# A change to a kernel

A Trainium2 kernel in Tile for eight cores. Each change is traced through the code before it is run; then its result is given, and at the end why.

## The inputs

From the reference program:

~~~python
D_MODEL = 1024
BATCH = 1
SEQ = 512
DEPTH = 1
CHUNK = 64
Q_BLOCK = 128
GLA_HEADS = 4
GLA_DK = 64
GLA_DV = 128
GLA_LOWRANK = 16
GLA_TAU = 16.0
FOX_HEADS = 8
FOX_HD = 64
D_FF = 2816
CONV_W = 3
EPS = 1e-6
GLA_WIDTH = GLA_HEADS * GLA_DV
FOX_WIDTH = FOX_HEADS * FOX_HD
IN_SPLITS = (GLA_HEADS * GLA_DK, GLA_HEADS * GLA_DK, GLA_WIDTH, GLA_WIDTH, GLA_LOWRANK,
             FOX_WIDTH, FOX_WIDTH, FOX_WIDTH, FOX_HEADS, D_MODEL, D_MODEL)
IN_COLS = sum(IN_SPLITS)
IN_OFFSETS = tuple(int(v) for v in np.cumsum(IN_SPLITS)[:-1])
kernel_name = 'hybrid_gla_fox_convffn_block'
_drawn_inputs = setup_float32
def setup_float32(seed: int = 0) -> dict:
    key = jax.random.key(0)
    ks = jax.random.split(key, 20)
    L = DEPTH
    nrm = jax.random.normal
    return {
        'x': nrm(ks[0], (BATCH, SEQ, D_MODEL), jnp.float32),
        'norm_mix_g': 1.0 + 0.02 * nrm(ks[1], (L, D_MODEL), jnp.float32),
        'w_in': nrm(ks[2], (L, D_MODEL, IN_COLS), jnp.float32) * D_MODEL ** -0.5,
        'gla_alpha_w2': nrm(ks[3], (L, GLA_LOWRANK, GLA_HEADS * GLA_DK), jnp.float32) * GLA_LOWRANK ** -0.5,
        'gla_alpha_b': 0.1 * nrm(ks[4], (L, GLA_HEADS * GLA_DK), jnp.float32),
        'gla_out_norm_g': 1.0 + 0.02 * nrm(ks[5], (L, GLA_WIDTH), jnp.float32),
        'fox_forget_b': 3.0 + nrm(ks[6], (L, FOX_HEADS), jnp.float32),
        'fox_q_norm_g': 1.0 + 0.02 * nrm(ks[7], (L, FOX_HD), jnp.float32),
        'fox_k_norm_g': 1.0 + 0.02 * nrm(ks[8], (L, FOX_HD), jnp.float32),
        'gate_b': 0.1 * nrm(ks[9], (L, 2, D_MODEL), jnp.float32),
        'w_gla_branch': nrm(ks[10], (L, GLA_WIDTH, D_MODEL), jnp.float32) * GLA_WIDTH ** -0.5,
        'w_fox_branch': nrm(ks[11], (L, FOX_WIDTH, D_MODEL), jnp.float32) * FOX_WIDTH ** -0.5,
        'w_out': nrm(ks[12], (L, D_MODEL, D_MODEL), jnp.float32) * D_MODEL ** -0.5,
        'norm_ffn_g': 1.0 + 0.02 * nrm(ks[13], (L, D_MODEL), jnp.float32),
        'w_up': nrm(ks[14], (L, D_MODEL, 2 * D_FF), jnp.float32) * D_MODEL ** -0.5,
        'conv_w': nrm(ks[15], (L, CONV_W, D_FF), jnp.float32) * CONV_W ** -0.5,
        'conv_b': 0.02 * nrm(ks[16], (L, D_FF), jnp.float32),
        'w_down': nrm(ks[17], (L, D_FF, D_MODEL), jnp.float32) * D_FF ** -0.5,
        'norm_final_g': 1.0 + 0.02 * nrm(ks[18], (D_MODEL,), jnp.float32),
    }
def setup_float32(seed=0):
    import zlib
    import numpy as np
    out = dict(_drawn_inputs(seed))
    spreads = {}
    factors = {'norm_mix_g': 3.38,
     'gla_alpha_b': 3.805,
     'gla_out_norm_g': 8.0,
     'fox_q_norm_g': 8.0,
     'fox_k_norm_g': 8.0,
     'gate_b': 3.737,
     'norm_ffn_g': 11.284,
     'conv_b': 16.702,
     'norm_final_g': 8.444}
    for name, (base, spread) in spreads.items():
        noise = np.random.default_rng([zlib.crc32(name.encode()), seed]).standard_normal(out[name].shape)
        drawn = base * np.exp(spread * noise) if base else spread * noise
        out[name] = __import__('jax').numpy.asarray(drawn.astype(out[name].dtype))
    for name, factor in factors.items():
        out[name] = (out[name] * factor).astype(out[name].dtype)
    return out
def setup_inputs():
    return {k: jnp.asarray(v).astype(jnp.bfloat16) for k, v in setup_float32(0).items()}
~~~

## The kernel

This version passes the check below.

~~~python
import numpy as np
from concourse import bass, mybir
from concourse.masks import make_identity
FP = mybir.dt.float32
BF = mybir.dt.bfloat16
U8 = mybir.dt.uint8
AF = mybir.ActivationFunctionType
ALU = mybir.AluOpType
GROUPS = [list(range(8))]
ALL8 = ("core_a", "core_b", "hbm")
PAIRS = ("core_a", "core_b")
EPS = 1e-6
FT = (128, 128, 96)
def input_shard_spec():
    return {
        "gla_alpha_w2": (None, None, PAIRS),
        "gla_alpha_b": (None, PAIRS),
        "gla_out_norm_g": (None, PAIRS),
        "fox_forget_b": (None, ALL8),
        "gate_b": (None, None, ALL8),
        "conv_w": (None, None, ALL8),
        "conv_b": (None, ALL8),
    }
def kernel(tc, ins, outs):
    nc = tc.nc
    out = outs[0]
    with (
        tc.sbuf_pool(name="sb", bufs=1) as sb,
        tc.psum_pool(name="ps", bufs=8) as pp,
    ):
        def T(name, shape, dt=BF):
            return sb.tile(shape, dt, name=name)
        def F32(cols=512, parts=128):
            t = sb.tile([128, 512], FP, name="f32", tag="f32", bufs=9)
            return t[:parts, 0:cols]
        def PS(shape=(128, 512), dt=FP):
            return pp.tile(list(shape), dt, name="bank", tag="bank")
        evgate = T("evgate", [128, 8, 2, 64])
        evg = T("evg", [128, 8, 64])
        evf = T("evf", [128, 8, 64])
        evh = T("evh", [128, 8, 8, 64])
        evu = [T(f"evu{i}", [128, 8, 64]) for i in range(3)]
        fin = T("fin", [128, 8, 512])
        nc.scalar.preload_act_table_set("natural_log_exp_and_others")
        x = ins["x"]
        xt = [T(f"xt{t}", [128, 1024]) for t in range(4)]
        for t in range(4):
            nc.sync.dma_start(out=xt[t][:], in_=x[0, t * 128:(t + 1) * 128, :])
        pid = nc.sync.partition_id()
        hp = pid // 2
        wi = ins["w_in"][0].rearrange("(k p) c -> p k c", p=128)
        def wload(dst, off, n):
            nc.sync.dma_start(out=dst, in_=wi[:, :, bass.ds(off, n)])
        wtm = T("wtm", [128, 8, 209])
        wgqk = T("wgqk", [128, 8, 128])
        wfqk = T("wfqk", [128, 8, 128])
        wgr = T("wgr", [128, 8, 128])
        wgt = T("wgt", [128, 8, 2, 128])
        nc.sync.dma_start(out=wtm[:, :, 0:16], in_=wi[:, :, 1536:1552])
        wload(wtm[:, :, 16:17], pid + 3088, 1)
        wload(wtm[:, :, 81:209], hp * 128 + 512, 128)
        wload(wtm[:, :, 17:81], pid * 64 + 2576, 64)
        wload(wgqk[:, :, 0:64], hp * 64, 64)
        wload(wgqk[:, :, 64:128], hp * 64 + 256, 64)
        wload(wfqk[:, :, 0:64], pid * 64 + 1552, 64)
        wload(wfqk[:, :, 64:128], pid * 64 + 2064, 64)
        w2d = T("w2d", [16, 128])
        for h in range(2):
            nc.sync.dma_start(out=w2d[:, h * 64:(h + 1) * 64], in_=ins["gla_alpha_w2"][0])
        wload(wgr[:], hp * 128 + 1024, 128)
        wload(wgt[:, :, 0, :], pid * 128 + 3096, 128)
        wload(wgt[:, :, 1, :], pid * 128 + 4120, 128)
        xsl = T("xsl", [64, 1024])
        nc.sync.dma_start(out=xsl[:], in_=x[0, bass.ds(pid * 64, 64), :])
        wgb = T("wgb", [128, 4, 1024])
        nc.sync.dma_start(out=wgb[:], in_=ins["w_gla_branch"][0].rearrange("(k p) c -> p k c", p=128))
        wfb = T("wfb", [128, 4, 1024])
        nc.sync.dma_start(out=wfb[:], in_=ins["w_fox_branch"][0].rearrange("(k p) c -> p k c", p=128))
        wo = T("wo", [128, 8, 1024])
        nc.sync.dma_start(out=wo[:], in_=ins["w_out"][0].rearrange("(k p) c -> p k c", p=128))
        wu = T("wu", [128, 8, 2, 352])
        wuv = ins["w_up"][0].rearrange("(k p) c -> p k c", p=128)
        nc.sync.dma_start(out=wu[:, :, 0, :], in_=wuv[:, :, bass.ds(pid * 352, 352)])
        nc.sync.dma_start(out=wu[:, :, 1, :], in_=wuv[:, :, bass.ds(pid * 352 + 2816, 352)])
        wd = T("wd", [128, 3, 8, 1024])
        wdv = ins["w_down"][0].rearrange("(r f) c -> f r c", r=8)
        for i in range(3):
            for h in range(2):
                nc.sync.dma_start(out=wd[:FT[i], i, 4 * h:4 * h + 4, :], in_=wdv[i * 128:i * 128 + FT[i], 4 * h:4 * h + 4, :])
        cb = T("cb", [128, 48])
        nc.gpsimd.memset(cb[:], 0.0)
        g = nc.gpsimd.dma_start
        cols = lambda a: a.rearrange("o (k p) -> p (o k)", p=128)
        g(out=cb[:, 0:8], in_=cols(ins["norm_mix_g"]))
        for h in range(2):
            g(out=cb[h * 64:(h + 1) * 64, 27:28], in_=ins["gla_alpha_b"].rearrange("o p -> p o"))
        g(out=cb[:, 29:30], in_=ins["fox_forget_b"].partition_broadcast(128) if False else ins["fox_forget_b"][0:1, :].to_broadcast([128, 1]))
        g(out=cb[0:64, 28:29], in_=ins["fox_q_norm_g"].rearrange("o p -> p o"))
        g(out=cb[64:128, 28:29], in_=ins["fox_k_norm_g"].rearrange("o p -> p o"))
        g(out=cb[:, 24:25], in_=ins["gla_out_norm_g"].rearrange("o p -> p o"))
        g(out=cb[:, 25:27], in_=ins["gate_b"][0].rearrange("g p -> p g"))
        g(out=cb[:, 8:16], in_=cols(ins["norm_ffn_g"]))
        for i in range(3):
            g(out=cb[:FT[i], 30 + 3 * i:33 + 3 * i], in_=ins["conv_w"][0, :, i * 128:i * 128 + FT[i]].rearrange("j p -> p j"))
            g(out=cb[:FT[i], 39 + i:40 + i], in_=ins["conv_b"][:, i * 128:i * 128 + FT[i]].rearrange("o p -> p o"))
        g(out=cb[:, 16:24], in_=ins["norm_final_g"].rearrange("(k p) -> p k", p=128))
        cf = T("cf", [128, 48], FP)
        nc.vector.tensor_copy(cf[:], cb[:])
        nc.vector.tensor_scalar(cf[0:64, 28:29], cf[0:64, 28:29], 0.125, None, op0=ALU.mult)
        nc.vector.tensor_scalar(cf[:, 25:27], cf[:, 25:27], -1.0, None, op0=ALU.mult)
        par = np.zeros((2, 128, 1), np.float32)
        par[0, 0:64] = 1.0
        par[1, 64:128] = 1.0
        ptab = nc.inline_tensor(par, name="parity")
        pmask = T("pmask", [128, 1], FP)
        nc.sync.dma_start(out=pmask[:], in_=ptab[bass.ds(pid % 2, 1), :, :].rearrange("o p f -> (o p) f"))
        ident = T("ident", [128, 128])
        make_identity(nc, ident[:])
        ones = T("ones", [128, 128])
        nc.gpsimd.memset(ones[:], 1.0)
        blk2 = T("blk2", [128, 128])
        nc.gpsimd.memset(blk2[:], 0.0)
        nc.gpsimd.memset(blk2[0:64, 0:64], 1.0)
        nc.gpsimd.memset(blk2[64:128, 64:128], 1.0)
        uo = T("uo", [128, 512])
        nc.gpsimd.memset(uo[:], 1.0)
        nc.gpsimd.affine_select(uo[:, 0:128], uo[:, 0:128], [[1, 128]], ALU.is_ge, 0.0, base=0, channel_multiplier=-1)
        tri = T("tri", [128, 128])
        nc.gpsimd.memset(tri[:], 0.0)
        nc.gpsimd.affine_select(tri[:], tri[:], [[-1, 128]], ALU.is_ge, -1e30, base=0, channel_multiplier=1)
        gmf = T("gmf", [128, 128])
        nc.gpsimd.affine_select(gmf[:], blk2[:], [[1, 128]], ALU.is_ge, 0.0, base=0, channel_multiplier=-1)
        gm = T("gm", [128, 4, 128], U8)
        for j in range(4):
            nc.gpsimd.tensor_copy(gm[:, j, :], gmf[:])
        m01 = T("m01", [128, 512], FP)
        nc.gpsimd.memset(m01[:], 1.0)
        nc.gpsimd.memset(m01[:].rearrange("p (n l) -> p n l", l=64)[:, :, 0:1], 0.0)
        pc = T("pc", [128, 4], FP)
        nc.gpsimd.memset(pc[:, 0:1], EPS)
        nc.gpsimd.memset(pc[0:64, 1:2], 1.0 / 16)
        nc.gpsimd.memset(pc[64:128, 1:2], -1.0 / 16)
        nc.gpsimd.memset(pc[0:64, 2:3], float(np.log(0.125)))
        nc.gpsimd.memset(pc[64:128, 2:3], 0.0)
        epsc = pc[:, 0:1]
        scb = T("scb", [128, 4, 128])
        nc.gpsimd.memset(scb[:], 0.0)
        sendf = T("sendf", [128, 512])
        act = nc.scalar.activation
        vec = nc.vector
        mm = nc.tensor.matmul
        def rsqrt_mean(dst, src, n, tmp):
            act(tmp, src, AF.Ln, bias=pc[0:dst.shape[0], 0:1], scale=1.0 / n)
            act(dst, tmp, AF.Exp, scale=-0.5)
        hT = T("hT", [128, 8, 512])
        junk = T("junk", [128, 1024])
        hn = xt
        st = T("st", [128, 16], FP)
        tmps = []
        for t in range(4):
            act(junk[:], xt[t][:], AF.Square, accum_out=st[:, t:t + 1])
            rsqrt_mean(st[:, 8 + t:9 + t], st[:, t:t + 1], 1024, st[:, 4 + t:5 + t])
            vec.tensor_scalar(hn[t][:], xt[t][:], st[:, 8 + t:9 + t], None, op0=ALU.mult)
            pt = PS([128, 8, 128], BF)
            for k in range(8):
                nc.tensor.transpose(pt[:, k, :], hn[t][:, k * 128:(k + 1) * 128], ident[:])
            vec.tensor_tensor(hT[:, :, t * 128:(t + 1) * 128], pt[:], cf[:, 0:8].unsqueeze(2).to_broadcast([128, 8, 128]), op=ALU.mult)
        tm = T("tm", [128, 4, 209])
        vd = T("vd", [128, 4, 2, 64])
        ffc = T("ffc", [128, 4], FP)
        for t in range(4):
            p = PS([128, 209])
            for k in range(8):
                mm(p[:], lhsT=hT[:, k, t * 128:(t + 1) * 128], rhs=wtm[:, k, :], start=(k == 0), stop=(k == 7))
            act(tm[:, t, 0:209], p[:], AF.Copy)
            vec.tensor_copy(vd[:, t], p[:, 17:81].unsqueeze(1).to_broadcast([128, 2, 64]))
            vec.tensor_scalar(ffc[:, t:t + 1], p[:, 16:17], cf[:, 29:30], None, op0=ALU.add)
        def proj(w):
            p = PS()
            for k in range(8):
                mm(p[:], lhsT=w[:, k, :], rhs=hT[:, k, :], start=(k == 0), stop=(k == 7))
            return p
        glrT = T("glrT", [16, 512])
        pg = PS([16, 512], BF)
        for t in range(4):
            nc.tensor.transpose(pg[:, t * 128:(t + 1) * 128], tm[:, t, 0:16], ident[:])
        vec.tensor_copy(glrT[:], pg[:])
        pa = PS()
        mm(pa[:], lhsT=w2d[:], rhs=glrT[:], start=True, stop=True)
        ga = F32()
        gb = F32()
        gc = F32()
        ab = cf[:, 27:28]
        act(ga[:], pa[:], AF.Abs, bias=ab)
        vec.tensor_scalar(gb[:], pa[:], ab, 0.0, op0=ALU.add, op1=ALU.min)
        act(ga[:], ga[:], AF.Exp, scale=-1.0)
        act(ga[:], ga[:], AF.Ln, bias=1.0)
        vec.tensor_tensor(gb[:], gb[:], ga[:], op=ALU.subtract)
        vec.tensor_tensor_scan(gc[:], m01[:], gb[:], 0.0, op0=ALU.mult, op1=ALU.add)
        ge = F32()
        act(ge[:], gc[:], AF.Exp, scale=pc[:, 1:2], bias=pc[:, 2:3])
        gd = T("gd", [64, 8], FP)
        act(gd[:], gc[0:64, :].rearrange("p (n l) -> p n l", l=64)[:, :, 63], AF.Exp, scale=1.0 / 16)
        pgqk = proj(wgqk)
        qe = T("qe", [64, 512])
        ke = T("ke", [64, 512])
        kd = T("kd", [64, 512])
        vec.tensor_tensor(qe[:], pgqk[0:64, :], ge[0:64, :], op=ALU.mult)
        vec.tensor_tensor(ke[:], pgqk[64:128, :], ge[64:128, :], op=ALU.mult)
        nc.gpsimd.tensor_tensor(kd[:].rearrange("p (n l) -> p n l", l=64), ke[:].rearrange("p (n l) -> p n l", l=64),
                                gd[:].unsqueeze(2).to_broadcast([64, 8, 64]), op=ALU.mult)
        pfqk = proj(wfqk)
        fsq = T("fsq", [128, 512])
        act(fsq[:], pfqk[:], AF.Square)
        pss = PS()
        mm(pss[:], lhsT=blk2[:], rhs=fsq[:], start=True, stop=True)
        fr = F32()
        act(fr[:], pss[:], AF.Ln, bias=epsc, scale=1.0 / 64)
        act(fr[:], fr[:], AF.Exp, scale=-0.5)
        qT = T("qT", [64, 512])
        kT = T("kT", [64, 512])
        vec.scalar_tensor_tensor(qT[:], pfqk[0:64, :], cf[0:64, 28:29], fr[0:64, :], op0=ALU.mult, op1=ALU.mult)
        vec.scalar_tensor_tensor(kT[:], pfqk[64:128, :], cf[64:128, 28:29], fr[64:128, :], op0=ALU.mult, op1=ALU.mult)
        fl = T("fl", [128, 4, 4], FP)
        fh = T("fh", [128, 4])
        flo = T("flo", [128, 4])
        act(fl[:, 0, :], ffc[:], AF.Abs)
        act(fl[:, 1, :], fl[:, 0, :], AF.Exp, scale=-1.0)
        act(fl[:, 2, :], fl[:, 1, :], AF.Ln, bias=1.0)
        vec.scalar_tensor_tensor(fl[:, 3, :], ffc[:], 0.0, fl[:, 2, :], op0=ALU.min, op1=ALU.subtract)
        vec.tensor_scalar(fh[:], fl[:, 3, :], -1.0, None, op0=ALU.mult)
        vec.scalar_tensor_tensor(flo[:], fl[:, 3, :], -1.0, fh[:], op0=ALU.mult, op1=ALU.subtract)
        pcB = PS()
        for j in range(4):
            for i, s in enumerate((fh, flo)):
                mm(pcB[:, j * 128:], lhsT=s[:, j:j + 1].to_broadcast([128, 128]), rhs=uo[:, 0:512 - 128 * j],
                   start=(j == 0 and i == 0), stop=(j == 3 and i == 1), skip_group_check=True)
        cB = F32()
        act(cB[:], pcB[:], AF.Copy)
        lg = [F32((t + 1) * 128) for t in range(4)]
        pm = [T(f"pm{t}", [128, (t + 1) * 128]) for t in range(4)]
        pT = [T(f"pT{t}", [128, t + 1, 128]) for t in range(4)]
        dg = [T(f"dg{t}", [128, 128]) for t in range(4)]
        fs = T("fs", [128, 4, 4], FP)
        poT = PS()
        for t in range(4):
            w = (t + 1) * 128
            s = PS([128, w])
            mm(s[:], lhsT=qT[:, t * 128:w], rhs=kT[:, 0:w], start=True, stop=False, skip_group_check=True)
            mm(s[:, t * 128:w], lhsT=ident[:], rhs=tri[:], start=False, stop=True, skip_group_check=True)
            vec.tensor_tensor_reduce(lg[t][:], s[:], cB[:, 0:w], 1.0, -3e38, ALU.add, ALU.max, accum_out=fs[:, 0, t:t + 1])
            vec.tensor_scalar(fs[:, 1, t:t + 1], fs[:, 0, t:t + 1], -1.0, None, op0=ALU.mult)
            act(pm[t][:], lg[t][:], AF.Exp, bias=fs[:, 1, t:t + 1], accum_out=fs[:, 2, t:t + 1])
            vec.reciprocal(fs[:, 3, t:t + 1], fs[:, 2, t:t + 1])
            vec.tensor_scalar(dg[t][:], ident[:], fs[:, 3, t:t + 1], None, op0=ALU.mult)
            pp_t = PS([128, t + 1, 128])
            for j in range(t + 1):
                mm(pp_t[:, j, :], lhsT=pm[t][:, j * 128:(j + 1) * 128], rhs=dg[t][:], start=True, stop=True)
            act(pT[t][:], pp_t[:], AF.Copy)
            for j in range(t + 1):
                mm(poT[:, t * 128:w], lhsT=vd[:, j].rearrange("p a d -> p (a d)"), rhs=pT[t][:, j, :], start=(j == 0), stop=(j == t), skip_group_check=True)
        vec.tensor_scalar(sendf[:], poT[:], pmask[:, 0:1], None, op0=ALU.mult)
        gv = lambda t, lo=0, hi=128: tm[lo:hi, t, 81:209]
        pkd = PS([128, 4, 64], BF)
        for t in range(4):
            nc.tensor.transpose(pkd[:, t, :], kd[:, t * 128:(t + 1) * 128], ident[0:64, 0:64])
        kdt = T("kdt", [128, 4, 64])
        vec.tensor_copy(kdt[:], pkd[:])
        pkv = [PS([64, 4, 128]), PS([64, 4, 128])]
        for n in range(7):
            b = (n % 2) * 64
            mm(pkv[n % 2][:, n // 2, :], lhsT=kdt[b:b + 64, n // 2, :], rhs=gv(n // 2, b, b + 64), start=True, stop=True)
        S = F32(256, 64).rearrange("p (n d) -> p n d", n=2)
        Sb = T("Sb", [64, 7, 128])
        vec.tensor_copy(S[:, 0, :], pkv[0][:, 0, :])
        nc.gpsimd.tensor_copy(Sb[:, 0, :], S[:, 0, :])
        for n in range(1, 7):
            vec.scalar_tensor_tensor(S[:, n % 2, :], S[:, 1 - n % 2, :], gd[:, n:n + 1], pkv[n % 2][:, n // 2, :], op0=ALU.mult, op1=ALU.add)
            nc.gpsimd.tensor_copy(Sb[:, n, :], S[:, n % 2, :])
        psc = PS([128, 4, 128])
        for t in range(4):
            mm(psc[:, t, :], lhsT=ke[:, t * 128:(t + 1) * 128], rhs=qe[:, t * 128:(t + 1) * 128], start=True, stop=True)
        vec.copy_predicated(scb[:], gm[:], psc[:])
        pog = PS()
        for t in range(4):
            mm(pog[:, t * 128:(t + 1) * 128], lhsT=gv(t), rhs=scb[:, t, :], start=(t == 0), stop=False, skip_group_check=True)
        for n in range(1, 8):
            mm(pog[:, n * 64:(n + 1) * 64], lhsT=Sb[:, n - 1, :], rhs=qe[:, n * 64:(n + 1) * 64], start=False, stop=(n == 7), skip_group_check=True)
        gsq = T("gsq", [128, 512])
        act(gsq[:], pog[:], AF.Square)
        pgs = PS()
        mm(pgs[:], lhsT=ones[:], rhs=gsq[:], start=True, stop=True)
        grs = F32()
        act(grs[:], pgs[:], AF.Ln, bias=epsc, scale=1.0 / 128)
        act(grs[:], grs[:], AF.Exp, scale=-0.5)
        pgr = proj(wgr)
        sl = F32()
        act(sl[:], pgr[:], AF.Exp, scale=-1.0)
        act(sl[:], sl[:], AF.Ln, bias=1.0)
        act(sl[:], sl[:], AF.Exp, scale=-1.0)
        vec.tensor_tensor(sl[:], pgr[:], sl[:], op=ALU.mult)
        sendgt = T("sendgt", [128, 8, 2, 64])
        for i in range(2):
            p = PS()
            for k in range(8):
                mm(p[:], lhsT=wgt[:, k, i, :], rhs=hT[:, k, :], start=(k == 0), stop=(k == 7))
            e = F32()
            act(e[:], p[:], AF.Exp, scale=-1.0, bias=cf[:, 25 + i:26 + i])
            act(e[:], e[:], AF.Ln, bias=1.0)
            act(sendgt[:, :, i, :], e[:].rearrange("p (s t) -> p s t", t=64), AF.Exp, scale=-1.0)
        sendg = T("sendg", [128, 512])
        go = F32()
        vec.scalar_tensor_tensor(go[:], pog[:], cf[:, 24:25], grs[:], op0=ALU.mult, op1=ALU.mult)
        vec.tensor_tensor(sendg[:], go[:], sl[:], op=ALU.mult)
        pxs = PS([128, 8, 64], BF)
        for k in range(8):
            nc.tensor.transpose(pxs[:, k, :], xsl[:, k * 128:(k + 1) * 128], ident[0:64, 0:64])
        xs = T("xs", [128, 8, 64])
        vec.tensor_copy(xs[:], pxs[:])
        s3 = lambda a: a.rearrange("p (s t) -> p s t", t=64)
        shared = [evgate[:], evg[:], evf[:], evh[:], fin[:]] + [e[:] for e in evu]
        with tc.collective(replica_groups=GROUPS, shared_outs=shared, sems=8) as cc:
            A2A = "R p S f -> S p R f"
            def a2a(i, dst, src, pat=A2A):
                inc = cc.remote_dma_broadcast_einops(dst, src, remote_sem=cc.sems[i], rearrange=pat)
                cc.wait_inc(cc.sems[i], inc, acquire=[dst])
            a2a(0, evf[:], s3(sendf[:]))
            a2a(1, evgate[:].rearrange("p r i t -> p r (i t)"), sendgt[:].rearrange("p s i t -> p s (i t)"))
            a2a(2, evg[:], s3(sendg[:]))
            of = T("of", [128, 4, 64])
            vec.tensor_tensor(of[:], evf[:, 0::2, :], evf[:, 1::2, :], op=ALU.add)
            psf = PS([128, 8, 64])
            for m in range(8):
                for j in range(4):
                    mm(psf[:, m, :], lhsT=wfb[:, j, m * 128:(m + 1) * 128], rhs=of[:, j, :], start=(j == 0), stop=(j == 3))
            psg = PS([128, 8, 64])
            y = T("y", [128, 8, 64])
            yf = F32().rearrange("p (k t) -> p k t", t=64)
            yg = F32().rearrange("p (k t) -> p k t", t=64)
            vec.tensor_tensor(yf[:], psf[:], evgate[:, :, 1, :], op=ALU.mult)
            for m in range(8):
                for j in range(4):
                    mm(psg[:, m, :], lhsT=wgb[:, j, m * 128:(m + 1) * 128], rhs=evg[:, 2 * j, :], start=(j == 0), stop=(j == 3))
            vec.tensor_tensor(yg[:], psg[:], evgate[:, :, 0, :], op=ALU.mult)
            vec.tensor_tensor(y[:], yf[:], yg[:], op=ALU.add)
            px = PS([128, 8, 64])
            for k in range(8):
                for m in range(8):
                    mm(px[:, m, :], lhsT=wo[:, k, m * 128:(m + 1) * 128], rhs=y[:, k, :],
                       start=(k == 0 and m == 0), stop=(k == 7), skip_group_check=True)
            xn = T("xn", [128, 8, 64], FP)
            vec.tensor_tensor(xn[:], px[:], xs[:], op=ALU.add)
            xq = T("xq", [128, 8, 64])
            act(xq[:], xn[:], AF.Square)
            pxq = PS([128, 64])
            for k in range(8):
                mm(pxq[:], lhsT=ones[:], rhs=xq[:, k, :], start=(k == 0), stop=(k == 7))
            xr = T("xr", [128, 64], FP)
            act(xr[:], pxq[:], AF.Ln, bias=epsc, scale=1.0 / 1024)
            act(xr[:], xr[:], AF.Exp, scale=-0.5)
            xg = F32().rearrange("p (k t) -> p k t", t=64)
            vec.tensor_tensor(xg[:], xn[:], cf[:, 8:16].unsqueeze(2).to_broadcast([128, 8, 64]), op=ALU.mult)
            h2 = T("h2", [128, 8, 64])
            vec.tensor_tensor(h2[:], xg[:], xr[:].unsqueeze(1).to_broadcast([128, 8, 64]), op=ALU.mult)
            inc = cc.remote_dma_broadcast_einops(evh[:].rearrange("p r k t -> p r (k t)"), h2[:].rearrange("p k t -> p (k t)"),
                                                 remote_sem=cc.sems[3], repeat="R p f -> S p R f")
            cc.wait_inc(cc.sems[3], inc, acquire=[evh[:]])
            nc.scalar.preload_act_table_set("gelu_apprx_tanh_and_others")
            for i in range(3):
                F = FT[i]
                ps = []
                for j in range(2):
                    p = PS([F, 8, 64])
                    for k in range(8):
                        mm(p[:], lhsT=wu[:, k, j, i * 128:i * 128 + F], rhs=evh[:, :, k, :], start=(k == 0), stop=(k == 7))
                    ps.append(p[:].rearrange("p r t -> p (r t)"))
                a, v = ps
                w = lambda j: cf[:F, 30 + 3 * i + j:31 + 3 * i + j]
                c = F32(512, F)
                act(c[:], a, AF.Identity, scale=w(2), bias=cf[:F, 39 + i:40 + i])
                vec.scalar_tensor_tensor(c[:, 1:], a[:, 0:511], w(1), c[:, 1:], op0=ALU.mult, op1=ALU.add)
                vec.scalar_tensor_tensor(c[:, 2:], a[:, 0:510], w(0), c[:, 2:], op0=ALU.mult, op1=ALU.add)
                act(c[:], c[:], AF.Gelu_apprx_tanh)
                u = T(f"u{i}", [F, 512])
                vec.tensor_tensor(u[:], c[:], v, op=ALU.mult)
                a2a(4 + i, evu[i][:F], s3(u[:]))
            pd = PS([128, 8, 64])
            for i in range(3):
                F = FT[i]
                for r in range(8):
                    for m in range(8):
                        mm(pd[:, m, :], lhsT=wd[:F, i, r, m * 128:(m + 1) * 128], rhs=evu[i][:F, r, :],
                           start=(i == 0 and r == 0 and m == 0), stop=(i == 2 and r == 7), skip_group_check=True)
            z = F32().rearrange("p (k t) -> p k t", t=64)
            vec.tensor_tensor(z[:], pd[:], xn[:], op=ALU.add)
            zq = T("zq", [128, 8, 64])
            act(zq[:], z[:], AF.Square)
            pzq = PS([128, 1])
            for h in range(2):
                for k in range(8):
                    mm(pzq[h * 64:(h + 1) * 64], lhsT=zq[:, k, :], rhs=ones[:, 0:1], start=(k == 0), stop=(k == 7))
            zr = T("zr", [128, 2], FP)
            rsqrt_mean(zr[:, 1:2], pzq[:], 1024, zr[:, 0:1])
            zg = T("zg", [128, 8, 64])
            vec.tensor_tensor(zg[:], z[:], cf[:, 16:24].unsqueeze(2).to_broadcast([128, 8, 64]), op=ALU.mult)
            pz = PS([128, 512], BF)
            for k in range(8):
                h = k // 4
                nc.tensor.transpose(pz[h * 64:(h + 1) * 64, (k % 4) * 128:(k % 4 + 1) * 128], zg[:, k, :], ident[:])
            zo = T("zo", [128, 512])
            vec.tensor_scalar(zo[:], pz[:], zr[:, 1:2], None, op0=ALU.mult)
            inc = cc.remote_dma_broadcast_einops(fin[:], zo[:], remote_sem=cc.sems[7], repeat="R p f -> S p R f")
            cc.wait_inc(cc.sems[7], inc, acquire=[fin[:]])
        for h in range(2):
            nc.sync.dma_start(out=out[0].rearrange("(r p) f -> p r f", p=64)[:, :, h * 512:(h + 1) * 512], in_=fin[h * 64:(h + 1) * 64])
~~~

## The check

Each version is built for the chip and then run in the instruction-level simulator with its race detector on. The run must end, and the outputs must be finite and agree with the reference within bounds. A version can fail by a data race, a semaphore race, a deadlock, NaN or inf, wrong values, a read of memory that it has not written, or a refusal by the build. The simulator fills memory that was never written with NaN and refuses most reads of bytes that still belong to an earlier tile. Tile gives a tile its slot at its first write; tiles of one tag take their slots in the order in which the code first writes them, while other ready work may be reordered; a deadlock over slots is found when the kernel is built. The race detector takes semaphore waits and drains, with what follows from them, as order. Queue order serves between TensorE's matmuls and transposes, except in the row-tile case below; on another engine it does not order a compute instruction's write after an earlier compute instruction's read, whatever the distance. It also counts as data races, when nothing orders them, two engines on one PSUM bank and 32-partition quadrant, reads included; two matmuls from different row tiles of one tiling mode into one bank and quadrant; and two Pool instructions in which different Q7 cores both read or both write the same 16 partitions, the cores being counted from each operand's start partition. A wait on an engine's compute instruction covers its earlier compute instructions. Most reads of SBUF or PSUM bytes last written under another tensor's name are refused, padding included.

## Change 1, to the kernel above

~~~diff
--- before.py
+++ after.py
@@ -42,6 +42,17 @@
         evu = [T(f"evu{i}", [128, 8, 64]) for i in range(3)]
         fin = T("fin", [128, 8, 512])
         nc.scalar.preload_act_table_set("natural_log_exp_and_others")
+        ident = T("ident", [128, 128])
+        make_identity(nc, ident[:])
+        cg = T("cg", [128, 8])
+        cc_ab = T("cab", [128, 1])
+        c1 = T("c1", [128, 3])
+        cgate = T("cgate", [128, 2])
+        c2 = T("c2", [128, 32])
+        nc.gpsimd.memset(c2[:], 0.0)
+        nc.scalar.dma_start(out=cg[:], in_=ins["norm_mix_g"].rearrange("o (k p) -> p (o k)", p=128))
+        for h in range(2):
+            nc.scalar.dma_start(out=cc_ab[h * 64:(h + 1) * 64, :], in_=ins["gla_alpha_b"].rearrange("o p -> p o"))
         x = ins["x"]
         xt = [T(f"xt{t}", [128, 1024]) for t in range(4)]
         for t in range(4):
@@ -87,65 +98,67 @@
         for i in range(3):
             for h in range(2):
                 nc.sync.dma_start(out=wd[:FT[i], i, 4 * h:4 * h + 4, :], in_=wdv[i * 128:i * 128 + FT[i], 4 * h:4 * h + 4, :])
-        cb = T("cb", [128, 48])
-        nc.gpsimd.memset(cb[:], 0.0)
         g = nc.gpsimd.dma_start
         cols = lambda a: a.rearrange("o (k p) -> p (o k)", p=128)
-        g(out=cb[:, 0:8], in_=cols(ins["norm_mix_g"]))
-        for h in range(2):
-            g(out=cb[h * 64:(h + 1) * 64, 27:28], in_=ins["gla_alpha_b"].rearrange("o p -> p o"))
-        g(out=cb[:, 29:30], in_=ins["fox_forget_b"].partition_broadcast(128) if False else ins["fox_forget_b"][0:1, :].to_broadcast([128, 1]))
-        g(out=cb[0:64, 28:29], in_=ins["fox_q_norm_g"].rearrange("o p -> p o"))
-        g(out=cb[64:128, 28:29], in_=ins["fox_k_norm_g"].rearrange("o p -> p o"))
-        g(out=cb[:, 24:25], in_=ins["gla_out_norm_g"].rearrange("o p -> p o"))
-        g(out=cb[:, 25:27], in_=ins["gate_b"][0].rearrange("g p -> p g"))
-        g(out=cb[:, 8:16], in_=cols(ins["norm_ffn_g"]))
-        for i in range(3):
-            g(out=cb[:FT[i], 30 + 3 * i:33 + 3 * i], in_=ins["conv_w"][0, :, i * 128:i * 128 + FT[i]].rearrange("j p -> p j"))
-            g(out=cb[:FT[i], 39 + i:40 + i], in_=ins["conv_b"][:, i * 128:i * 128 + FT[i]].rearrange("o p -> p o"))
-        g(out=cb[:, 16:24], in_=ins["norm_final_g"].rearrange("(k p) -> p k", p=128))
-        cf = T("cf", [128, 48], FP)
-        nc.vector.tensor_copy(cf[:], cb[:])
-        nc.vector.tensor_scalar(cf[0:64, 28:29], cf[0:64, 28:29], 0.125, None, op0=ALU.mult)
-        nc.vector.tensor_scalar(cf[:, 25:27], cf[:, 25:27], -1.0, None, op0=ALU.mult)
+        col = lambda a: a.rearrange("o p -> p o")
+        g(out=c1[:, 0:1], in_=ins["fox_forget_b"][0:1, :].to_broadcast([128, 1]))
+        g(out=c1[0:64, 1:2], in_=col(ins["fox_q_norm_g"]))
+        g(out=c1[64:128, 1:2], in_=col(ins["fox_k_norm_g"]))
+        g(out=c1[:, 2:3], in_=col(ins["gla_out_norm_g"]))
         par = np.zeros((2, 128, 1), np.float32)
         par[0, 0:64] = 1.0
         par[1, 64:128] = 1.0
         ptab = nc.inline_tensor(par, name="parity")
         pmask = T("pmask", [128, 1], FP)
         nc.sync.dma_start(out=pmask[:], in_=ptab[bass.ds(pid % 2, 1), :, :].rearrange("o p f -> (o p) f"))
-        ident = T("ident", [128, 128])
-        make_identity(nc, ident[:])
+        cgf = T("cgf", [128, 8], FP)
+        nc.vector.tensor_copy(cgf[:], cg[:])
+        abf = T("abf", [128, 1], FP)
+        nc.vector.tensor_copy(abf[:], cc_ab[:])
+        c1f = T("c1f", [128, 3], FP)
+        nc.vector.tensor_copy(c1f[:], c1[:])
+        nc.vector.tensor_scalar(c1f[0:64, 1:2], c1f[0:64, 1:2], 0.125, None, op0=ALU.mult)
+        fb, gqk, gout = c1f[:, 0:1], c1f[:, 1:2], c1f[:, 2:3]
         ones = T("ones", [128, 128])
-        nc.gpsimd.memset(ones[:], 1.0)
+        nc.vector.memset(ones[:], 1.0)
         blk2 = T("blk2", [128, 128])
-        nc.gpsimd.memset(blk2[:], 0.0)
-        nc.gpsimd.memset(blk2[0:64, 0:64], 1.0)
-        nc.gpsimd.memset(blk2[64:128, 64:128], 1.0)
+        nc.vector.memset(blk2[:], 0.0)
+        nc.vector.memset(blk2[0:64, 0:64], 1.0)
+        nc.vector.memset(blk2[64:128, 64:128], 1.0)
+        m01 = T("m01", [128, 512])
+        nc.vector.memset(m01[:], 1.0)
+        nc.vector.memset(m01[:].rearrange("p (n l) -> p n l", l=64)[:, :, 0:1], 0.0)
+        pc = T("pc", [128, 4], FP)
+        nc.vector.memset(pc[:, 0:1], EPS)
+        nc.vector.memset(pc[0:64, 1:2], 1.0 / 16)
+        nc.vector.memset(pc[64:128, 1:2], -1.0 / 16)
+        nc.vector.memset(pc[0:64, 2:3], float(np.log(0.125)))
+        nc.vector.memset(pc[64:128, 2:3], 0.0)
+        epsc = pc[:, 0:1]
+        scb = T("scb", [128, 4, 128])
+        nc.vector.memset(scb[:], 0.0)
         uo = T("uo", [128, 512])
-        nc.gpsimd.memset(uo[:], 1.0)
-        nc.gpsimd.affine_select(uo[:, 0:128], uo[:, 0:128], [[1, 128]], ALU.is_ge, 0.0, base=0, channel_multiplier=-1)
+        nc.vector.memset(uo[:, 128:512], 1.0)
+        nc.gpsimd.affine_select(uo[:, 0:128], ones[:], [[1, 128]], ALU.is_ge, 0.0, base=0, channel_multiplier=-1)
         tri = T("tri", [128, 128])
-        nc.gpsimd.memset(tri[:], 0.0)
-        nc.gpsimd.affine_select(tri[:], tri[:], [[-1, 128]], ALU.is_ge, -1e30, base=0, channel_multiplier=1)
+        zer = T("zer", [128, 128])
+        nc.vector.memset(zer[:], 0.0)
+        nc.gpsimd.affine_select(tri[:], zer[:], [[-1, 128]], ALU.is_ge, -1e30, base=0, channel_multiplier=1)
         gmf = T("gmf", [128, 128])
         nc.gpsimd.affine_select(gmf[:], blk2[:], [[1, 128]], ALU.is_ge, 0.0, base=0, channel_multiplier=-1)
         gm = T("gm", [128, 4, 128], U8)
-        for j in range(4):
-            nc.gpsimd.tensor_copy(gm[:, j, :], gmf[:])
-        m01 = T("m01", [128, 512], FP)
-        nc.gpsimd.memset(m01[:], 1.0)
-        nc.gpsimd.memset(m01[:].rearrange("p (n l) -> p n l", l=64)[:, :, 0:1], 0.0)
-        pc = T("pc", [128, 4], FP)
-        nc.gpsimd.memset(pc[:, 0:1], EPS)
-        nc.gpsimd.memset(pc[0:64, 1:2], 1.0 / 16)
-        nc.gpsimd.memset(pc[64:128, 1:2], -1.0 / 16)
-        nc.gpsimd.memset(pc[0:64, 2:3], float(np.log(0.125)))
-        nc.gpsimd.memset(pc[64:128, 2:3], 0.0)
-        epsc = pc[:, 0:1]
-        scb = T("scb", [128, 4, 128])
-        nc.gpsimd.memset(scb[:], 0.0)
+        nc.vector.tensor_copy(gm[:], gmf[:].unsqueeze(1).to_broadcast([128, 4, 128]))
         sendf = T("sendf", [128, 512])
+        g(out=cgate[:], in_=ins["gate_b"][0].rearrange("g p -> p g"))
+        gbf = T("gbf", [128, 2], FP)
+        nc.vector.tensor_scalar(gbf[:], cgate[:], -1.0, None, op0=ALU.mult)
+        g(out=c2[:, 0:8], in_=cols(ins["norm_ffn_g"]))
+        for i in range(3):
+            g(out=c2[:FT[i], 16 + 3 * i:19 + 3 * i], in_=ins["conv_w"][0, :, i * 128:i * 128 + FT[i]].rearrange("j p -> p j"))
+            g(out=c2[:FT[i], 25 + i:26 + i], in_=ins["conv_b"][:, i * 128:i * 128 + FT[i]].rearrange("o p -> p o"))
+        g(out=c2[:, 8:16], in_=ins["norm_final_g"].rearrange("(k p) -> p k", p=128))
+        c2f = T("c2f", [128, 32], FP)
+        nc.vector.tensor_copy(c2f[:], c2[:])
         act = nc.scalar.activation
         vec = nc.vector
         mm = nc.tensor.matmul
@@ -164,7 +177,7 @@
             pt = PS([128, 8, 128], BF)
             for k in range(8):
                 nc.tensor.transpose(pt[:, k, :], hn[t][:, k * 128:(k + 1) * 128], ident[:])
-            vec.tensor_tensor(hT[:, :, t * 128:(t + 1) * 128], pt[:], cf[:, 0:8].unsqueeze(2).to_broadcast([128, 8, 128]), op=ALU.mult)
+            vec.tensor_tensor(hT[:, :, t * 128:(t + 1) * 128], pt[:], cgf[:].unsqueeze(2).to_broadcast([128, 8, 128]), op=ALU.mult)
         tm = T("tm", [128, 4, 209])
         vd = T("vd", [128, 4, 2, 64])
         ffc = T("ffc", [128, 4], FP)
@@ -174,7 +187,7 @@
                 mm(p[:], lhsT=hT[:, k, t * 128:(t + 1) * 128], rhs=wtm[:, k, :], start=(k == 0), stop=(k == 7))
             act(tm[:, t, 0:209], p[:], AF.Copy)
             vec.tensor_copy(vd[:, t], p[:, 17:81].unsqueeze(1).to_broadcast([128, 2, 64]))
-            vec.tensor_scalar(ffc[:, t:t + 1], p[:, 16:17], cf[:, 29:30], None, op0=ALU.add)
+            vec.tensor_scalar(ffc[:, t:t + 1], p[:, 16:17], fb, None, op0=ALU.add)
         def proj(w):
             p = PS()
             for k in range(8):
@@ -190,7 +203,7 @@
         ga = F32()
         gb = F32()
         gc = F32()
-        ab = cf[:, 27:28]
+        ab = abf[:, 0:1]
         act(ga[:], pa[:], AF.Abs, bias=ab)
         vec.tensor_scalar(gb[:], pa[:], ab, 0.0, op0=ALU.add, op1=ALU.min)
         act(ga[:], ga[:], AF.Exp, scale=-1.0)
@@ -219,8 +232,8 @@
         act(fr[:], fr[:], AF.Exp, scale=-0.5)
         qT = T("qT", [64, 512])
         kT = T("kT", [64, 512])
-        vec.scalar_tensor_tensor(qT[:], pfqk[0:64, :], cf[0:64, 28:29], fr[0:64, :], op0=ALU.mult, op1=ALU.mult)
-        vec.scalar_tensor_tensor(kT[:], pfqk[64:128, :], cf[64:128, 28:29], fr[64:128, :], op0=ALU.mult, op1=ALU.mult)
+        vec.scalar_tensor_tensor(qT[:], pfqk[0:64, :], gqk[0:64], fr[0:64, :], op0=ALU.mult, op1=ALU.mult)
+        vec.scalar_tensor_tensor(kT[:], pfqk[64:128, :], gqk[64:128], fr[64:128, :], op0=ALU.mult, op1=ALU.mult)
         fl = T("fl", [128, 4, 4], FP)
         fh = T("fh", [128, 4])
         flo = T("flo", [128, 4])
@@ -305,12 +318,12 @@
             for k in range(8):
                 mm(p[:], lhsT=wgt[:, k, i, :], rhs=hT[:, k, :], start=(k == 0), stop=(k == 7))
             e = F32()
-            act(e[:], p[:], AF.Exp, scale=-1.0, bias=cf[:, 25 + i:26 + i])
+            act(e[:], p[:], AF.Exp, scale=-1.0, bias=gbf[:, i:i + 1])
             act(e[:], e[:], AF.Ln, bias=1.0)
             act(sendgt[:, :, i, :], e[:].rearrange("p (s t) -> p s t", t=64), AF.Exp, scale=-1.0)
         sendg = T("sendg", [128, 512])
         go = F32()
-        vec.scalar_tensor_tensor(go[:], pog[:], cf[:, 24:25], grs[:], op0=ALU.mult, op1=ALU.mult)
+        vec.scalar_tensor_tensor(go[:], pog[:], gout, grs[:], op0=ALU.mult, op1=ALU.mult)
         vec.tensor_tensor(sendg[:], go[:], sl[:], op=ALU.mult)
         pxs = PS([128, 8, 64], BF)
         for k in range(8):
@@ -359,7 +372,7 @@
             act(xr[:], pxq[:], AF.Ln, bias=epsc, scale=1.0 / 1024)
             act(xr[:], xr[:], AF.Exp, scale=-0.5)
             xg = F32().rearrange("p (k t) -> p k t", t=64)
-            vec.tensor_tensor(xg[:], xn[:], cf[:, 8:16].unsqueeze(2).to_broadcast([128, 8, 64]), op=ALU.mult)
+            vec.tensor_tensor(xg[:], xn[:], c2f[:, 0:8].unsqueeze(2).to_broadcast([128, 8, 64]), op=ALU.mult)
             h2 = T("h2", [128, 8, 64])
             vec.tensor_tensor(h2[:], xg[:], xr[:].unsqueeze(1).to_broadcast([128, 8, 64]), op=ALU.mult)
             inc = cc.remote_dma_broadcast_einops(evh[:].rearrange("p r k t -> p r (k t)"), h2[:].rearrange("p k t -> p (k t)"),
@@ -375,9 +388,9 @@
                         mm(p[:], lhsT=wu[:, k, j, i * 128:i * 128 + F], rhs=evh[:, :, k, :], start=(k == 0), stop=(k == 7))
                     ps.append(p[:].rearrange("p r t -> p (r t)"))
                 a, v = ps
-                w = lambda j: cf[:F, 30 + 3 * i + j:31 + 3 * i + j]
+                w = lambda j: c2f[:F, 16 + 3 * i + j:17 + 3 * i + j]
                 c = F32(512, F)
-                act(c[:], a, AF.Identity, scale=w(2), bias=cf[:F, 39 + i:40 + i])
+                act(c[:], a, AF.Identity, scale=w(2), bias=c2f[:F, 25 + i:26 + i])
                 vec.scalar_tensor_tensor(c[:, 1:], a[:, 0:511], w(1), c[:, 1:], op0=ALU.mult, op1=ALU.add)
                 vec.scalar_tensor_tensor(c[:, 2:], a[:, 0:510], w(0), c[:, 2:], op0=ALU.mult, op1=ALU.add)
                 act(c[:], c[:], AF.Gelu_apprx_tanh)
@@ -402,7 +415,7 @@
             zr = T("zr", [128, 2], FP)
             rsqrt_mean(zr[:, 1:2], pzq[:], 1024, zr[:, 0:1])
             zg = T("zg", [128, 8, 64])
-            vec.tensor_tensor(zg[:], z[:], cf[:, 16:24].unsqueeze(2).to_broadcast([128, 8, 64]), op=ALU.mult)
+            vec.tensor_tensor(zg[:], z[:], c2f[:, 8:16].unsqueeze(2).to_broadcast([128, 8, 64]), op=ALU.mult)
             pz = PS([128, 512], BF)
             for k in range(8):
                 h = k // 4
~~~

### Trace

**Step 1. The diff, hunk by hunk.**
- Top: `ident` and `make_identity` move before the `x` loads. New bf16 tiles are `cg` [128,8], `cab` [128,1], `c1` [128,3], `cgate` [128,2] and `c2` [128,32]. `c2` is cleared by Pool, and three DMAs are issued from the ACT queue.
- Constants: `cb`/`cf` are removed and `cgf`, `abf`, `c1f`, `gbf`, `c2f` (fp32) added. Most memsets go from Pool to Vector. `m01` becomes bf16, `zer` is new, `uo`/`tri` are selected out of place, and `gm` is one Vector copy.
- Readers: `hT` (`cgf`), `ffc` (`fb`), `ab` (`abf`), `qT`/`kT` (`gqk`), the gate bias (`gbf`), `go` (`gout`), `xg`, conv and `zg` (`c2f`).
- No PSUM tile, `f32` or `bank` tag, or `cc.sems` index changes.

**Step 2. Is every byte of each new staging tile written before its widening copy?**
- `cg`: `"o (k p) -> p (o k)"` with p=128 on 1024 values gives [128,8], the whole tile.
- `cab`: `gla_alpha_b` has 256 columns over four pairs, so 64 per core. h=0 writes partitions 0-63 and h=1 writes 64-127, which is complete.
- `c1`: column 0 is a broadcast to 128 partitions. Column 1 gets q on 0-63 and k on 64-127. Column 2 gets 512/4 = 128 values. There is no memset here, and none is missing.
- `cgate`: `gate_b` is 2 x 1024, sharded by eight into 2 x 128, so [128,2] is full.
- `c2`: only part is covered. Columns 28-31 and partitions 96-127 of the i=2 conv columns have no DMA. `nc.gpsimd.memset(c2[:], 0.0)` writes those first, so `tensor_copy(c2f[:], c2[:])` meets no NaN.

**Step 3. Do the column numbers agree between writer and reader?**
- `c2`: norm_ffn is written at 0:8 and read at `c2f[:, 0:8]`. norm_final is written at 8:16 and read at 8:16.
- conv_w for i=0 is written at 16:19, for i=1 at 19:22 and for i=2 at 22:25. `w(j)` reads 16+3i+j, so i=0 reads 16, 17, 18 and i=2, j=2 reads 24.
- conv_b is written at 25, 26, 27 and read at 25+i. It does not collide with 24.
- `c1f`: `fb` is column 0, `gqk` column 1, `gout` column 2, matching the writes.
- Scalings: 0.125 is applied to `c1f[0:64, 1:2]`, the q half only, as on `cf[0:64, 28:29]`. The gate bias is negated once in `gbf` and read as `gbf[:, i:i + 1]`.
- A surviving `cf` or `cb` reader would be a Python error. Old readers were columns 0:8, 29, 27, 28 twice, 25+i, 24, 8:16, 30+3i+j, 39+i and 16:24; each has a replacing line. `rsqrt_mean` uses `pc`, which remains.

**Step 4. Can `m01` be bf16 in the scan?**
- Its values are 0.0 and 1.0, exact in bf16. The first memset fills 512 columns and the second zeroes columns 0, 64, ..., 448, stride 64 elements.
- `vec.tensor_tensor_scan(gc[:], m01[:], gb[:], 0.0, ...)` keeps fp32 `gb` and fp32 output `gc`. The Vector page says compute is fp32 internally, and streams convert on load. The accumulated result is fp32, so a low-precision accumulation check has nothing to catch in the output.
- Both inputs start at partition 0, so the different-quadrant hang does not arise. The numbers are identical to before.

**Step 5. Are the masks equal to the old ones?**
- `uo`: columns 128:512 get 1.0 from Vector and columns 0:128 from the select over `ones`. The old code selected over its own 1.0 values. The two writes are disjoint and cover 512 columns.
- `tri`: the select over `zer` keeps 0 where p - j >= 0 and fills -1e30 elsewhere, as before.
- `gmf` is still taken from `blk2`. `gm` copies it through a step-0 middle dimension to [128,4,128], and 0/1 convert to U8 exactly. Its partition dimension is untouched by the broadcast, so the operand is legal.

**Step 6. Are the cross-engine handoffs ordered, and can they cycle?**
- Pool selects read `ones`, `zer`, `blk2`, all written by Vector. Vector's `gm` copy reads Pool's `gmf`. These are tile accesses outside a critical section, so Tile emits the waits.
- Pool in code order: `c2` memset, identity, `c1` DMAs, selects, `cgate` and `c2` DMAs. Vector: `cgf`, `abf`, `c1f`, memsets, `gm`, `gbf`, `c2f`.
- Vector's `c1f` needs Pool's early DMAs. Pool's selects need Vector's later memsets. `gm` needs `gmf`, and `gbf` needs a still later Pool DMA. Every edge points forward in the code, and each tile has its own name with one slot, so no cycle forms.
- `blk2` is overwritten by two further Vector memsets after the whole-tile one, and `c1f` is scaled in place. Same-engine order alone would be weak; Tile tracks these dependencies too.

**Step 7. Do Pool cores overlap from different start partitions?**
- The partition-64 memsets of `blk2` and `pc` have left Pool. The remaining selects start at partition 0 on all operands, so core k keeps partitions 16k onward. The new layout gives the detector fewer candidates.

**Step 8. Are the ACT-queue DMAs legal?**
- ACT DMAs are HWDGE. No cast is involved, bf16 to bf16, and a cast is what HWDGE may not do.
- `cg` has 2-byte runs: 128 x 8 = 1024 elements, about 64 per engine at k=16, far under 65,535. It is slow, not wrong.
- `cab` halves start at partitions 0 and 64 with one element each. The partition step is in dimension 0.
- The ACT sequencer's other work, `Square` on `xt`, does not read `cg`; `cgf` on Vector waits for the DMA's tile dependency.

**Step 9. Operand rules at changed readers.**
- `kT` takes PSUM `pfqk[64:128]`, `gqk[64:128]` and `fr[64:128]`: scalar and SBUF tensor share quadrant 2.
- `qT` has scalar and tensor both at 0. `gqk` is an access pattern that is sliced again on partitions only, giving [64,1].
- Scalars are fp32 columns, 4-byte aligned. `xg` and `zg` read two SBUF tensors starting at partition 0.
- `pc` halves are written by Vector at partitions 0 and 64; columns 0, 1 and 2 are complete. Column 3 is never read.

**Step 10. Space.**
`m01` gives back 1024 bytes per partition. `zer` adds 256, and the small constants are of the order of the removed `cb` and `cf`. The total falls, so no sum is needed.

**Step 11. Weighing.**
No fault stands. The riskiest new access is the widening read of `c2`, only partly covered by DMA; it is closed by `nc.gpsimd.memset(c2[:], 0.0)`. Next is the bf16 `m01` in the scan, closed by exact 0/1 values and an fp32 `gc`. Residual doubt lies in builder checks that the printed lines do not show. The forecast is a pass.

Verdict before the run: it passes the check (chance of passing: 88 in 100).

### Result

The version passed the check.

## Why change 1 passed

A near version read memory that it had not written, or went out of bounds:

~~~text
concourse.bass_interp.WorkerFailure: Worker process crashed during simulation: 1 (exit code 1), 2 (exit code 1), 3 (exit code 1), 4 (exit code 1), 5 (exit code 1), 6 (exit code 1), 7 (exit code 1), 8 (exit code 1)
Worker 1 raised RuntimeError: Attempt to read data for sbuf tensor cgate_117 (id: 18) accessed memory that's uninitialized
(The other workers' errors are in this exception's `raised`, and on stderr.)
~~~

From that version to this one:

~~~diff
--- before.py
+++ after.py
@@ -120,6 +120,4 @@
         nc.vector.tensor_scalar(c1f[0:64, 1:2], c1f[0:64, 1:2], 0.125, None, op0=ALU.mult)
         fb, gqk, gout = c1f[:, 0:1], c1f[:, 1:2], c1f[:, 2:3]
-        gbf = T("gbf", [128, 2], FP)
-        nc.vector.tensor_scalar(gbf[:], cgate[:], -1.0, None, op0=ALU.mult)
         ones = T("ones", [128, 128])
         nc.vector.memset(ones[:], 1.0)
@@ -153,4 +151,6 @@
         sendf = T("sendf", [128, 512])
         g(out=cgate[:], in_=ins["gate_b"][0].rearrange("g p -> p g"))
+        gbf = T("gbf", [128, 2], FP)
+        nc.vector.tensor_scalar(gbf[:], cgate[:], -1.0, None, op0=ALU.mult)
         g(out=c2[:, 0:8], in_=cols(ins["norm_ffn_g"]))
         for i in range(3):
~~~

The near version broke at a constant tile read before its load. The change splits one staging tile into `cg`, `cab`, `c1`, `cgate` and `c2`, each with its own later widening op.

`cgate` has no memset. Its only writer is `g(out=cgate[:], in_=ins["gate_b"][0].rearrange("g p -> p g"))`, and its only reader is `nc.vector.tensor_scalar(gbf[:], cgate[:], -1.0, None, op0=ALU.mult)`. In this version the DMA stands directly above that read. Tile then records a read after a write, and Vector waits for the load.

The near version has the same two lines the other way round: the `gbf` lines follow `fb, gqk, gout`, well above the DMA. Tile takes dependencies in the order traced, so that read had no writer to wait for, and the later DMA became a write after a read. The message names `cgate_117` as uninitialized, and `cgate` is the tile the moved lines read.

The rule comes from the message and the language's dependency tracking: outside loops, Tile itself gives a read no wait for a writer traced after it. The other widening copies keep that order: `cgf`, `abf` and `c1f` stand below their loads, and `c2f` below a memset and its loads.

On a chip. No chip run of this version is shown, and a pass in the simulator leaves that open.

The trace in hindsight. The forecast was right. Step 2 asked the right question and counted `cgate` as full ("so [128,2] is full"), but it tested coverage of the tile, not whether the load precedes `gbf`. Step 6 came nearest: "`gbf` needs a still later Pool DMA" and "Every edge points forward in the code"; that order is what holds, yet it was used against a cycle. Step 11 ranked `c2` as the riskiest access, though the near run shows `cgate`.

False, step 6: its Pool order begins "`c2` memset, identity", but in the code `make_identity(nc, ident[:])` stands above `nc.gpsimd.memset(c2[:], 0.0)`. Neither reads the other's tile, so the slip does not touch the argument against a cycle.

The pass settles the builder doubts, and the bf16 `m01` for the simulator only.

To carry over. When one constant tile is split into several with separate loads and widening ops, check for each new tile that its load stands above its first read in the code, as well as that the load, with any memset above that read, covers the whole tile.
